# A change to a kernel

A Trainium2 kernel in Tile for eight cores. Each change is traced through the code before it is run; then its result is given, and at the end why.

## The inputs

From the reference program:

~~~python
D_MODEL = 1024
BATCH = 1
SEQ = 256
DEPTH = 1
DEC_BATCH = 1
DEC_SEQ = 1024
PAST_LEN = 128
N_ATTN_HEADS = 8
N_KV_HEADS = 2
ATTN_HEAD_DIM = 64
WINDOW = 128
ATTN_BLOCK = 128
ROPE_THETA = 10000.0
N_GLA_HEADS = 4
GLA_KEY_DIM = 64
GLA_VALUE_DIM = 128
GLA_GATE_RANK = 16
GLA_GATE_NORMALIZER = 16.0
GLA_CHUNK = 64
D_FF = 2816
EPS = 1e-6
ATTN_Q = N_ATTN_HEADS * ATTN_HEAD_DIM
ATTN_KV = N_KV_HEADS * ATTN_HEAD_DIM
GLA_QK = N_GLA_HEADS * GLA_KEY_DIM
GLA_V = N_GLA_HEADS * GLA_VALUE_DIM
MIX_WIDTH = ATTN_Q + GLA_V
IN_SPLIT_OFFSETS = [ATTN_Q, ATTN_Q + ATTN_KV, ATTN_Q + 2 * ATTN_KV, ATTN_Q + 2 * ATTN_KV + GLA_QK, ATTN_Q + 2 * ATTN_KV + 2 * GLA_QK, ATTN_Q + 2 * ATTN_KV + 2 * GLA_QK + GLA_V, ATTN_Q + 2 * ATTN_KV + 2 * GLA_QK + 2 * GLA_V, ATTN_Q + 2 * ATTN_KV + 2 * GLA_QK + 2 * GLA_V + GLA_GATE_RANK]
IN_PROJ_WIDTH = ATTN_Q + 2 * ATTN_KV + 2 * GLA_QK + 2 * GLA_V + 2 * GLA_GATE_RANK
kernel_name = 'hymba_swa_gla_macaron_encoder'
def setup_float32(seed: int = 0) -> dict:
    key = jax.random.key(0)
    ks = jax.random.split(key, 24)
    f32 = jnp.float32
    def w(k, shape, fan_in):
        return jax.random.normal(k, shape, f32) * (fan_in ** -0.5)
    def gain(k, shape):
        return 1.0 + 0.01 * jax.random.normal(k, shape, f32)
    return {
        'x_prompt': jax.random.normal(ks[0], (BATCH, SEQ, D_MODEL), f32),
        'x_sample': jax.random.normal(ks[1], (DEC_BATCH, DEC_SEQ, D_MODEL), f32),
        'norm_ffn1': gain(ks[2], (DEPTH, D_MODEL)),
        'w_ffn1_gate': w(ks[3], (DEPTH, D_MODEL, D_FF), D_MODEL),
        'w_ffn1_up': w(ks[4], (DEPTH, D_MODEL, D_FF), D_MODEL),
        'w_ffn1_down': w(ks[5], (DEPTH, D_FF, D_MODEL), D_FF),
        'norm_mix': gain(ks[6], (DEPTH, D_MODEL)),
        'w_in': w(ks[7], (DEPTH, D_MODEL, IN_PROJ_WIDTH), D_MODEL),
        'attn_sink': 0.5 * jax.random.normal(ks[8], (DEPTH, N_ATTN_HEADS), f32),
        'w_gla_decay_fwd': w(ks[9], (DEPTH, GLA_GATE_RANK, GLA_QK), GLA_GATE_RANK),
        'b_gla_decay_fwd': 0.1 * jax.random.normal(ks[10], (DEPTH, GLA_QK), f32),
        'w_gla_decay_bwd': w(ks[11], (DEPTH, GLA_GATE_RANK, GLA_QK), GLA_GATE_RANK),
        'b_gla_decay_bwd': 0.1 * jax.random.normal(ks[12], (DEPTH, GLA_QK), f32),
        'gla_out_norm': gain(ks[13], (DEPTH, GLA_VALUE_DIM)),
        'w_out': w(ks[14], (DEPTH, MIX_WIDTH, D_MODEL), MIX_WIDTH),
        'norm_ffn2': gain(ks[15], (DEPTH, D_MODEL)),
        'w_ffn2_gate': w(ks[16], (DEPTH, D_MODEL, D_FF), D_MODEL),
        'w_ffn2_up': w(ks[17], (DEPTH, D_MODEL, D_FF), D_MODEL),
        'w_ffn2_down': w(ks[18], (DEPTH, D_FF, D_MODEL), D_FF),
        'norm_final': gain(ks[19], (D_MODEL,)),
    }
def setup_float32(seed=0):
    import zlib
    import numpy as np
    out = dict(_drawn_inputs(seed))
    spreads = {}
    factors = {'norm_ffn1': 8.0,
     'norm_mix': 6.739,
     'attn_sink': 8.0,
     'b_gla_decay_fwd': 4.622,
     'b_gla_decay_bwd': 4.784,
     'gla_out_norm': 8.0,
     'norm_ffn2': 8.0,
     'norm_final': 5.676}
    for name, (base, spread) in spreads.items():
        noise = np.random.default_rng([zlib.crc32(name.encode()), seed]).standard_normal(out[name].shape)
        drawn = base * np.exp(spread * noise) if base else spread * noise
        out[name] = __import__('jax').numpy.asarray(drawn.astype(out[name].dtype))
    for name, factor in factors.items():
        out[name] = (out[name] * factor).astype(out[name].dtype)
    return out
def setup_inputs():
    return {k: jnp.asarray(v).astype(jnp.bfloat16) for k, v in setup_float32(0).items()}
~~~

## The kernel

This version passes the check below. Parts that the changes do not touch are left out, as marked.

~~~python
from contextlib import ExitStack
import numpy as np
import ml_dtypes
from concourse import bass, mybir
from concourse.libnrt import (
    PhysicalAddress,
    get_dma_mask_from_physical,
    logical_to_physical_core_id,
)
BF = mybir.dt.bfloat16
F32 = mybir.dt.float32
I32 = mybir.dt.int32
AF = mybir.ActivationFunctionType
OP = mybir.AluOpType
PE = mybir.EngineType.PE
ACT = mybir.EngineType.Activation
SP = mybir.EngineType.SP
POOL = mybir.EngineType.Pool
NT = 320
ARMS = 128
EPS = 1e-6
SUBS = ((128, 192), (0, 128))
BLK = ((0, 128), (128, 128), (256, 64))
# ... lines 24 to 72 left out
    cst = np.zeros((128, 128 * 10), np.float32)
# ... lines 74 to 83 left out
    up, vp = np.arange(64)[:, None], np.arange(64)[None, :]
# ... lines 85 to 95 left out
NWARM = 24
def kernel(tc, ins, outs):
    nc = tc.nc
    V, S, G, T, D = nc.vector, nc.scalar, nc.gpsimd, nc.tensor, nc.sync
    tabs = {k: nc.inline_tensor(a, name="tab_" + k) for k, a in _tables().items()}
    pid = D.partition_id()
    par = pid % 2
    def arm_peer(arm, lg):
        pp = logical_to_physical_core_id(lg, arm.node_id_4, trn_type="TRN2")
        pa = PhysicalAddress.from_phys(pp)
        mask = get_dma_mask_from_physical(arm.pa.phys, pp)
        return dict(pid=pa.pnc, routing_id=pa.rid, dma_engine_mask=mask)
    def incs(arm, src, dst):
        a = logical_to_physical_core_id(src, arm.node_id_4, trn_type="TRN2")
        b = logical_to_physical_core_id(dst, arm.node_id_4, trn_type="TRN2")
        return bin(get_dma_mask_from_physical(a, b)).count("1")
    with ExitStack() as es:
# ... lines 113 to 116 left out
        def bank(name, dt=F32):
            return pb.tile([128, 512 if dt == F32 else 1024], dt, name=name, tag="b")
        def dbank(name):
            return pg.tile([128, 2, 512], F32, name=name, tag="gu")
# ... lines 121 to 123 left out
        def st(shape, dt, name, tag=None, til=None):
            a, b = ph[0], ph[0] if til is None else til
            size = int(np.prod(shape[1:])) * (4 if dt == F32 else 2)
            size = -(-size // 32) * 32
            if tag in tags:
                off = tags[tag]
            else:
                off = 0
                for o, e in sorted((o, e) for o, e, x, y in placed if x <= b and a <= y):
                    if off + size <= o:
                        break
                    off = max(off, e)
                if tag:
                    tags[tag] = off
            placed.append((off, off + size, a, b))
            return sb.tile(shape, dt, name=name, tag=name, offset=off)
        def wt(shape, dt, name, tag):
            return wk.tile(shape, dt, name=name, tag=tag)
        last_mm = [None]
        def keep(t, n):
            for i in range(n):
                T.matmul(t[:, 1, 320:512], lhsT=ones[:], rhs=xm[:, i % 8, 0:192], start=True, stop=True)
        def mm(out, lhsT, rhs, start, stop):
            last_mm[0] = T.matmul(out, lhsT=lhsT, rhs=rhs, start=start, stop=stop)
        def bc(ap, n):
            return ap.unsqueeze(1).to_broadcast([ap.shape[0], n, ap.shape[1]])
        r1 = st([128, 8, NT], BF, "r1", til=9)
        r2 = [st([128, 4, 192], BF, "r2_0", til=9), st([128, 4, 192], BF, "r2_1", til=9), st([128, 8, 128], BF, "r2_2", til=9)]
        r3 = [st([128, 4, 192], BF, f"r3_{i}", til=9) for i in range(2)]
        YP = ((0, 512), (512, 384), (896, 128))
        r3e = [st([128, w], BF, f"r3e_{i}", til=9) for i, (_, w) in enumerate(YP)]
# ... lines 155 to 159 left out
        fb = [None, st([128, 4, 1024], BF, "fb1", til=9), st([128, 2, 1024], BF, "fb2", til=9)]
        shared = [r1, rk, rvf, gr, *r2, *r3, *r3e, *fb0, *fb[1:]]
        cc = es.enter_context(
            tc.collective(replica_groups=[list(range(8))], shared_outs=[t[:] for t in shared], sems=24)
        )
        sems = list(cc.sems)
        def pair_send(dst, src):
            sem = sems.pop()
            for arm in tc.SwitchCoreId([POOL], n=128):
                peer = dict(
                    pid=arm.pa.pnc ^ 1,
                    routing_id=arm.pa.rid,
                    dma_engine_mask=get_dma_mask_from_physical(arm.pa.phys, arm.pa.phys ^ 1),
                )
                cc.remote_dma(dst, src, remote_sem=sem, **peer)
            return lambda: cc.wait_inc(sem, 16, acquire=[dst])
        es.enter_context(tc.manual_schedule(engines={PE, ACT, SP, POOL}))
        xs = [st([128, 1024], BF, f"xs{b}") for b in range(2)]
        xp = st([64, 1024], BF, "xp")
        cst = st([128, 1280], BF, "cst", til=9)
        idt = st([128, 128], BF, "idt", til=9)
        ident = idt[:]
        grow1 = st([8, 128], BF, "grow1")
        grow = st([25, 128], BF, "grow")
        def rows8(nm):
            return ins[nm][:].flatten().rearrange("(a b) -> a b", b=128)
        ones = st([128, 128], BF, "ones", til=9)
        V.memset(ones[:], 1.0)
        D.dma_start(out=xs[0][:], in_=ins["x_sample"][0, 0:128, :])
        S.dma_start(out=idt[:], in_=tabs["cst"][:, 0:128])
        D.dma_start(out=xs[1][:], in_=ins["x_sample"][0, 128:256, :])
        S.dma_start(out=grow1[:], in_=rows8("norm_ffn1"))
        S.dma_start(out=xp[:], in_=ins["x_prompt"][0, :, :])
        S.preload_act_table_set("natural_log_exp_and_others")
        FC = ((0, 2), (2, 4), (4, 6), (6, 8), (8, 10), (10, 11))
        def make_gu(i, til):
            wg, wu, loads = [], [], []
            for c, (a, b) in enumerate(FC):
                for lst, nm in ((wg, "gate"), (wu, "up")):
                    lst.append(st([128, 8, (b - a) * 128], BF, f"w{i}{nm}{c}", tag=f"w{nm}{c}", til=til))
            for c, (a, b) in enumerate(FC):
                for lst, nm in ((wg, "gate"), (wu, "up")):
                    src = ins[f"w_ffn{i}_{nm}"][0].rearrange("(k p) f -> p k f", p=128)
                    for kh in range(2 if i == 2 and b - a == 2 else 1):
                        ks = slice(4 * kh, 4 * kh + 4) if i == 2 and b - a == 2 else slice(0, 8)
                        loads.append((lst[c][:, ks, :], src[:, ks, a * 128 : b * 128]))
            def gate(k, f):
                c = [j for j, (a, b) in enumerate(FC) if a <= f < b][0]
                o = (f - FC[c][0]) * 128
                return wg[c][:, k, o : o + 128], wu[c][:, k, o : o + 128]
            return gate, loads
        def make_d(i, til):
            wd = [st([128, 1024], BF, f"w{i}d{k}", til=til) for k in range(11)]
            loads = [(wd[k][:], ins[f"w_ffn{i}_down"][0, k * 128 : k * 128 + 128, :]) for k in range(11)]
            return wd, loads
        gate1, lg1 = make_gu(1, 9)
        wd1, ld1 = make_d(1, 2)
        for o, i in lg1[:2]:
            D.dma_start(out=o, in_=i)
        eps = st([128, 1], F32, "eps", til=9)
        V.memset(eps[:], EPS)
        ln8 = st([128, 1], F32, "ln8", til=9)
        V.memset(ln8[:], float(np.log(0.125)))
        rope = st([128, 2, NT], BF, "rope", til=9)
        amask = st([128, 704], BF, "amask", til=9)
        gm = st([128, 6], F32, "gm", til=9)
        wdec = st([128, 256], BF, "wdec", til=9)
        sinkb = st([128, 10], BF, "sinkb", til=9)
# ... lines 228 to 248 left out
        D.dma_start(out=cst[:, 128:1280], in_=tabs["cst"][:, 128:1280])
        for i, nm in enumerate(("norm_mix", "norm_ffn2", "norm_final")):
            D.dma_start(out=grow[8 * i : 8 * i + 8, :], in_=rows8(nm))
        D.dma_start(out=grow[24:25, :], in_=ins["gla_out_norm"][:, :])
# ... lines 253 to 257 left out
        WK, WKS, WV, WGQ, WGK, WQ, WGG = 32, 160, 288, 608, 736, 864, 1120
        D.dma_start(out=win[:, :, 0:32], in_=w_in[:, :, 2304:2336])
        D.dma_start(out=win[:, :, 32:96], in_=w_in[:, :, bass.ds(par * 64 + 512, 64)])
        D.dma_start(out=win[:, :, WQ : WQ + 256], in_=w_in[:, :, bass.ds(par * 256, 256)])
        G.tensor_copy(out=win[:, :, 96:160], in_=win[:, :, 32:96])
# ... lines 263 to 265 left out
        wout = st([128, 4, 1024], BF, "wout", til=4)
# ... lines 267 to 277 left out
        def pump(n):
            for o, i in late[:n]:
                d = D.dma_start(out=o, in_=i)
                tc.add_manual_dep(
                    d.ins,
                    last_mm[0].ins.name,
                    mybir.DependencyInfo(mybir.DependencyClass.Sync, mybir.DependencyReason.DATA),
                    reason="paced weight load",
                )
            del late[:n]
# ... lines 288 to 292 left out
        xq = st([128, 8, NT], BF, "xq", til=1)
        warm = dbank("warm")
        def warmup(n):
            for i in range(n):
                T.matmul(warm[:, i % 2, 0:128], lhsT=ones[:], rhs=ones[:], start=True, stop=True)
        warmup(NWARM)
        tps = [bank("tp", BF) for mi in range(4)]
        tvs = [tp[:, 0 : 2 * NT].rearrange("p (a t) -> p a t", a=2) for tp in tps]
        gps = dbank("gps")
        for src, o, n in ((xs[0], 0, 128), (xs[1], 128, 128), (xp, 256, 64)):
            for m in range(8):
                T.transpose(tvs[m // 2][:, m % 2, o : o + n], src[:, 128 * m : 128 * m + 128], ident[0:n, 0:n])
            warmup(8 if o == 256 else 4)
            if o == 128:
                mm(gps[:, 0, 0:8], grow1[:], ident[0:8, 0:8], True, True)
                V.tensor_copy(out=gain1[:], in_=gps[:, 0, 0:8])
        for mi in range(4):
            for j in range(2):
                m = 2 * mi + j
                if mi == 1:
                    S.activation(xg[:, m, :], tvs[mi][:, j, :], AF.Copy, scale=gffn1[:, m : m + 1])
                else:
                    V.tensor_scalar(out=xg[:, m, :], in0=tvs[mi][:, j, :], scalar1=gffn1[:, m : m + 1], scalar2=None, op0=OP.mult)
            if mi:
                S.activation(xq[:, m - 1 : m + 1, :], tvs[mi][:], AF.Square)
        for mi in range(4):
            m = 2 * mi
            V.tensor_copy(out=xT[:, m : m + 2, :], in_=tvs[mi][:])
            if mi == 0:
                V.tensor_tensor(out=xq[:, m : m + 2, :], in0=xT[:, m : m + 2, :], in1=xT[:, m : m + 2, :], op=OP.mult)
        def rstat(ss, n, name, scale):
            ln = wt([128, NT], F32, "ln", "t1")
            S.activation(ln[:, 0:n], ss, AF.Ln, bias=eps[:], scale=scale)
            r = st([128, n], F32, name, til=ph[0] + (ph[0] == 3))
            S.activation(r[:], ln[:, 0:n], AF.Exp, scale=-0.5)
            return r
        ph[0] = 1
        h1 = st([128, 11, NT], BF, "h1", til=2)
        def gu1(gu, f, w):
            for k in range(8):
                mm(gu[:, w, 0:NT], gate1(k, f)[w], xg[:, k, :], k == 0, k == 7)
        def act1(gu, f):
            tmp = wt([128, 2, NT], BF, "gutmp", "t1")
            V.tensor_tensor(out=tmp[:], in0=gu[:, :, 0:NT], in1=bc(R1[:], 2), op=OP.mult)
            sl = wt([128, NT], BF, "slt", "t2")
            S.activation(sl[:], tmp[:, 0, :], AF.Silu)
            V.tensor_tensor(out=h1[:, f, :], in0=tmp[:, 1, :], in1=sl[:], op=OP.mult)
# ... lines 340 to 365 left out
        xmq = st([128, 8, NT], BF, "xmq", til=3)
        gate2, lg2 = make_gu(2, 9)
        late.extend(lg2)
        def down1(dn, m, ks):
            for k in ks:
                mm(dn[:, 0:NT], wd1[k][:, 128 * m : 128 * m + 128], h1[:, k, :], k == 0, k == 10)
                if m in (2, 4) and k == 4:
                    pump(2)
        def down1_out(dn, m):
            S.activation(s1[:, m, :], dn[:, 0:NT], AF.Copy, scale=0.5)
            V.scalar_tensor_tensor(
                out=x1[:, m, :], in0=dn[:, 0:NT], scalar=0.5, in1=xT[:, m, :], op0=OP.mult, op1=OP.add
            )
        def recv1(a, b):
            for m in range(a, b):
                V.tensor_tensor(out=x1[:, m, :], in0=x1[:, m, :], in1=r1[:, m, :], op=OP.add)
                if m not in XA:
                    V.tensor_scalar(out=xm[:, m, :], in0=x1[:, m, :], scalar1=gmix[:, m : m + 1], scalar2=None, op0=OP.mult)
        XA = ()
        def sq1(a, b):
            for m in range(a, b):
                if m in XA:
                    S.activation(xm[:, m, :], x1[:, m, :], AF.Copy, scale=gmix[:, m : m + 1])
                S.activation(xmq[:, m, :], x1[:, m, :], AF.Square)
        PIECES = ((0, 2), (2, 4), (4, 6), (6, 7), (7, 8))
# ... lines 391 to 393 left out
        for m in range(2):
            down1(dns[m], m, range(10, 11))
            down1_out(dns[m], m)
        waits = [pair_send(r1[:, 0:2, :], s1[:, 0:2, :])]
        for pi, (a, b) in enumerate(PIECES[1:], 1):
            for m in range(a, b):
                dn = bank("dn")
                down1(dn, m, range(11))
                down1_out(dn, m)
            waits.append(pair_send(r1[:, a:b, :], s1[:, a:b, :]))
            waits[pi - 1]()
            recv1(*PIECES[pi - 1])
            sq1(*PIECES[pi - 1])
        waits[4]()
        recv1(*PIECES[4])
        sq1(*PIECES[4])
# ... lines 410 to 418 left out
        amp = st([128, 4, 64], BF, "amp")
# ... lines 420 to 427 left out
        R = rstat(ss[:, 0:NT], NT, "Rm", 1.0 / 1024)
        V.tensor_tensor(out=rT[0:32, :], in0=pr[0:32, 0:NT], in1=R[0:32, :], op=OP.mult)
        csR = st([128, 2, NT], BF, "csR")
        V.tensor_tensor(out=csR[:], in0=rope[:], in1=bc(R[:], 2), op=OP.mult)
        kt = wt([128, 2, NT], BF, "kt", "t1")
        V.tensor_tensor(out=kt[:], in0=dk[:, :, 0:NT], in1=csR[:], op=OP.mult)
        kr = st([128, NT], BF, "kr")
        V.tensor_tensor(out=kr[:], in0=kt[:, 0, :], in1=kt[:, 1, :], op=OP.add)
        def ring(dst, src):
            sem = sems.pop()
            for arm in tc.SwitchCoreId([POOL], n=ARMS):
                lg = arm.logical
                base, r = lg - lg % 8, lg % 8
                g, p = r // 2, r % 2
                for j in range(3):
                    cc.remote_dma(dst[:, j, :], src[:], remote_sem=sem, **arm_peer(arm, base + 2 * ((g + 3 - j) % 4) + p))
                tot = sum(incs(arm, base + 2 * ((g + j) % 4) + p, lg) for j in (1, 2, 3))
                cc.wait_inc(sem, tot, acquire=[dst[:]])
        ring(rk, kr)
        pump(1)
# ... lines 448 to 452 left out
        def kpiece(b, j):
            i = b - 1 + j
            if i < 0:
                return rk[:, 2, 128:256], rv[2][:, 64:128]
            if i > 1:
                return rk[:, 0, 0:128], rv[0][:, 0:64]
            return kr[:, 128 * i : 128 * i + 128], va[:, i, :]
        JO = (0, 2, 1)
        def scores(b, hs):
            us_ = []
            for h in hs:
                e64 = slice(64 * (h % 2), 64 * (h % 2) + 64)
                sp = bank("sp")
                mm(sp[:, 0:256], ident, amask[:, 256 * b : 256 * b + 256], True, False)
                mm(sp[:, 384:385], ident, sinkb[:, h : h + 1], False, False)
                order = [1, 2, 0] if b == 0 else [0, 1, 2]
                for x, j in enumerate(order):
                    mm(
                        sp[:, 128 * JO[j] : 128 * JO[j] + 128], qr[e64, h // 2, 128 * b : 128 * b + 128], kpiece(b, j)[0][e64, :],
                        False, x == 2,
                    )
                us_.append((4 * b + h, sp))
            return us_
        def pscores():
# ... lines 477 to 487 left out
            return us_
        def smax(units, w):
            for u, sp in units:
                V.tensor_reduce(out=nm[:, u : u + 1], in_=sp[:, 0 : w + 1], axis=mybir.AxisListType.X, op=OP.max, negate=True)
        def sexp(units, w):
            ps = []
            for u, sp in units:
                p_ = st([128, 386], BF, f"p_{u}", tag=f"p_{u % 4}{u // 8}")
                S.activation(p_[:, 0 : w + 1], sp[:, 0 : w + 1], AF.Exp, bias=nm[:, u : u + 1], accum_out=den[:, u : u + 1])
                ps.append((u, p_))
            return ps
        def snorm(ps, eng=V):
            u0, u1 = ps[0][0], ps[-1][0] + 1
            V.reciprocal(rden[:, u0:u1], den[:, u0:u1])
            out = []
            for u, p_ in ps:
                rd = st([128, 128], BF, f"rd_{u}", tag=f"rd_{u % 4}{u // 8}")
                eng.tensor_scalar(out=rd[:], in0=ident, scalar1=rden[:, u : u + 1], scalar2=None, op0=OP.mult)
                out.append((p_, rd))
            return out
        def probs(b, hs, ps):
            pts = []
            for h, (p_, rd) in zip(hs, ps):
                tp = bank("ptp")
                for j in range(3):
                    mm(tp[:, 128 * j : 128 * j + 128], p_[:, 128 * JO[j] : 128 * JO[j] + 128], rd[:], True, True)
                pt = st([128, 384], BF, f"pt{b}{h}", tag=f"pt{h}")
                if h % 2 != b:
                    S.copy(out=pt[:], in_=tp[:, 0:384])
                else:
                    V.tensor_copy(out=pt[:], in_=tp[:, 0:384])
                pts.append(pt)
            return pts
        def attend(b, pts):
            for h in range(4):
                e, hp = h % 2, h // 2
                for j in range(3):
                    mm(
                        oT[64 * e : 64 * e + 64, hp, 128 * b : 128 * b + 128], kpiece(b, j)[1],
                        pts[h][:, 128 * j : 128 * j + 128], j == 0, j == 2,
                    )
            (V.tensor_copy if b else S.copy)(out=oma[:, :, 128 * b : 128 * b + 128], in_=oT[:, :, 128 * b : 128 * b + 128])
# ... lines 530 to 543 left out
        def pattend(pts):
            for hp in range(2):
                for e in range(2):
                    for s in range(4):
                        vv = va[0:64, 2, :] if s == 0 else rv[s - 1][0:64, 128:192]
                        mm(
                            oT[64 * e : 64 * e + 64, hp, 256:320], vv, pts[hp][:, 128 * s + 64 * e : 128 * s + 64 * e + 64], s == 0, s == 3
                        )
            V.tensor_copy(out=oma[:, :, 256:320], in_=oT[:, :, 256:320])
        dq = dbank("dq")
        def qproj(j):
            for k in range(8):
                mm(dq[:, j, 0:NT], win[:, k, WQ + 128 * j : WQ + 128 * j + 128], xm[:, k, :], k == 0, k == 7)
        qproj(0)
        pump(1)
        sn = bank("sn")
        for i, (o, n) in enumerate(BLK):
            for k in range(8):
                mm(sn[0:n, i : i + 1], xmq[:, k, o : o + n], ones[:, 0:1], k == 0, k == 7)
        z01, z2 = bank("z01"), bank("z2")
        for i, (o, n) in enumerate(BLK):
            dst = z01[:, 256 * i : 256 * i + 256] if i < 2 else z2[0:64, 0:256]
            mm(dst, rT[:, o : o + n], wdec[:], True, True)
        qproj(1)
        pump(1)
        la = st([128, 3, 256], BF, "la")
        zz = ((z01, 0, 128, 512), (z2, 2, 64, 256))
# ... lines 571 to 580 left out
            )
        qraw = st([128, 2, NT], BF, "qraw")
        S.activation(qraw[:], dq[:, :, 0:NT], AF.Copy, scale=0.125)
        qc = st([128, 2, NT], BF, "qc")
        G.tensor_tensor(out=qc[:], in0=qraw[:], in1=bc(csR[:, 0, :], 2), op=OP.mult)
        rn = st([128, 3], F32, "rn")
        for c, n in ((slice(0, 2), 128), (slice(2, 3), 64)):
            S.activation(rn[0:n, c], sn[0:n, c], AF.Ln, bias=eps[0:n], scale=1.0 / 1024)
            S.activation(rn[0:n, c], rn[0:n, c], AF.Exp, scale=-0.5)
        dg = dbank("dg")
        for j, w in ((0, WGQ), (1, WGK)):
            for k in range(8):
                mm(dg[:, j, 0:NT], win[:, k, w : w + 128], xm[:, k, :], k == 0, k == 7)
            pump(1)
        gqk = st([128, 2, NT], BF, "gqk")
        V.tensor_tensor(out=gqk[:], in0=dg[:, :, 0:NT], in1=bc(R[:], 2), op=OP.mult)
        def vblock(i):
            o, n = BLK[i]
            dvi = bank("dvi")
            for k in range(8):
                mm(dvi[0:n, 0:320], xm[:, k, o : o + n], win[:, k, WV : WV + 320], k == 0, k == 7)
            return dvi
        def vout(i, dvi):
            n = BLK[i][1]
            S.activation(gv[0:n, i, :], dvi[0:n, 64:320], AF.Copy, scale=rn[0:n, i : i + 1])
            V.tensor_scalar(out=va[0:n, i, :], in0=dvi[0:n, 0:64], scalar1=rn[0:n, i : i + 1], scalar2=None, op0=OP.mult)
# ... lines 607 to 627 left out
        V.tensor_tensor(out=dt_[:], in0=scv[:, :, :, 0], in1=scv[:, :, :, 1], op=OP.mult)
        gsd = vxf[:, 96:100].rearrange("p (a b) -> p a b", b=2)
        V.tensor_tensor(out=gsd[:, :, 0:1], in0=dt_[:, :, 0:1], in1=dt_[:, :, 1:2], op=OP.mult)
        V.tensor_copy(out=gsd[:, :, 1:2], in_=dt_[:, :, 2:3])
        ke = st([128, 2, NT], BF, "ke")
        V.tensor_tensor(out=ke[:], in0=bc(gqk[:, 1, :], 2), in1=e2[:], op=OP.mult)
# ... lines 634 to 644 left out
        qe = st([128, 2, NT], BF, "qe")
        V.tensor_tensor(out=qe[:], in0=bc(gqk[:, 0, :], 2), in1=e1[:], op=OP.mult)
        qs = wt([128, 2, NT], BF, "qs", "t1")
        V.tensor_tensor(out=qs[:], in0=qp[:, :, 0:NT], in1=bc(csR[:, 1, :], 2), op=OP.mult)
        qr = st([128, 2, NT], BF, "qr")
        V.tensor_tensor(out=qr[:], in0=qc[:], in1=qs[:], op=OP.add)
# ... lines 651 to 662 left out
        S.copy(out=kn[:, 0:4, :].rearrange("p a b -> p (a b)"), in_=ktp[0][:])
        V.tensor_copy(out=kn[:, 4:6, :].rearrange("p a b -> p (a b)"), in_=ktp[1][:, 0:256])
        V.tensor_copy(out=kn[0:64, 6:8, :].rearrange("p a b -> p (a b)"), in_=ktp[1][0:64, 256:512])
        dgg = dbank("dgg")
        def ggproj(j):
            for k in range(8):
                mm(dgg[:, j, 0:NT], win[:, k, WGG + 128 * j : WGG + 128 * j + 128], xm[:, k, :], k == 0, k == 7)
        ggproj(0)
        pump(2)
        C = st([128, 4, 3], F32, "C")
# ... lines 673 to 690 left out
        V.tensor_tensor(out=kd[:, 0:1], in0=sc[:, 0, 2:3], in1=dt_[:, 0, 0:1], op=OP.mult)
        V.tensor_tensor(out=kd[:, 1:2], in0=sc[:, 1, 1:2], in1=dt_[:, 1, 1:2], op=OP.mult)
        us, up = bank("us"), bank("up")
        def ustate(dst, parts):
            for h in range(2):
                for x, (c, i) in enumerate(parts):
                    n = BLK[i][1]
                    mm(
                        dst[64 * h : 64 * h + 64, :], kn[0:n, c, 64 * h : 64 * h + 64],
                        gv[0:n, i, 128 * h : 128 * h + 128], x == 0, x == len(parts) - 1,
                    )
        ustate(us[:, 0:128], ((4, 0), (2, 1)))
        ustate(us[:, 256:384], ((5, 1), (1, 0)))
        ustate(us[:, 128:256], ((6, 2),))
        ustate(us[:, 384:512], ((7, 2),))
        ustate(up[:, 0:128], ((0, 0),))
        ustate(up[:, 128:256], ((3, 1),))
        gs = st([128, 512], BF, "gs")
        S.copy(out=gs[:], in_=us[:])
        ring(gr, gs)
        Us = st([128, 2, 128], F32, "Us")
        S.activation(Us[:, 0, :], up[:, 0:128], AF.Copy, scale=sc[:, 0, 2:3])
        S.activation(Us[:, 1, :], up[:, 128:256], AF.Copy, scale=sc[:, 1, 1:2])
        ggproj(1)
        keep(dgg, 4)
        pump(1)
        ggr = st([128, 2, NT], BF, "ggr")
        V.tensor_tensor(out=ggr[:], in0=dgg[:, :, 0:NT], in1=bc(R[:], 2), op=OP.mult)
        sg = st([128, 2, NT], BF, "sg")
        gt = st([128, 2, NT], F32, "gt", tag="gt")
        gtb = st([128, 2, NT], BF, "gtb", tag="gtb")
        gmask = bc(cst[:, 1024:1280], 2)
        am = [st([128, 4, 128], BF, f"am{h}") for h in range(2)]
        aps = [bank("ap"), bank("ap")]
        for h in range(2):
            for i in range(2):
                for d in range(2):
                    c = (2 * i + d) * 128
                    o = 128 * i
                    mm(
                        aps[h][:, c : c + 128], ke[64 * h : 64 * h + 64, d, o : o + 128], qe[64 * h : 64 * h + 64, d, o : o + 128], True, True
                    )
        def amask_mul(h):
            V.tensor_tensor(
                out=am[h][:].rearrange("p (a b) c -> p a (b c)", a=2),
                in0=aps[h][:].rearrange("p (a c) -> p a c", a=2), in1=gmask, op=OP.mult,
            )
        app = dbank("app")
        for h in range(2):
            h64 = slice(64 * h, 64 * h + 64)
            for d in range(2):
                mm(app[0:64, h, 64 * d : 64 * d + 64], ke[h64, d, 256:320], qe[h64, d, 256:320], True, True)
        sc1 = scores(1, (0, 1))
        for h in range(2):
            smax(sc1[h : h + 1], 384)
            amask_mul(h)
        e1a = sexp(sc1, 384)
        pump(2)
        V.tensor_scalar(out=sg[:], in0=ggr[:], scalar1=-60.0, scalar2=None, op0=OP.max)
        S.activation(gt[:], sg[:], AF.Exp, scale=-1.0)
        sc1 = scores(1, (2, 3))
        smax(sc1, 384)
        e1a += sexp(sc1, 384)
        pump(2)
        for d in range(2):
            V.tensor_tensor(
                out=amp[0:64].rearrange("p (h d) c -> p h d c", d=2)[:, :, d, :],
                in0=app[0:64, :, 64 * d : 64 * d + 64],
                in1=bc(cst[0:64, 1024 + 128 * d : 1088 + 128 * d], 2),
                op=OP.mult,
            )
        ps1 = snorm(e1a, G)
        og = dbank("og")
        keep(og, 5)
        sin = [bank("sina"), bank("sinb")]
        for c in range(4):
            for j in range(3):
                dst = sin[c % 2][:, 128 * (c // 2) : 128 * (c // 2) + 128]
                mm(dst, diag[:, c, j, :], gr[:, j, 128 * c : 128 * c + 128], j == 0, j == 2)
        SS = {}
# ... lines 771 to 785 left out
        V.tensor_tensor(out=sg[:], in0=ggr[:], in1=gtb[:], op=OP.mult)
# ... lines 787 to 806 left out
        V.scalar_tensor_tensor(out=gt2[:], in0=og[:, :, 0:NT], scalar=ggla, in1=sg[:], op0=OP.mult, op1=OP.mult)
# ... lines 808 to 818 left out
        V.tensor_tensor(out=omg[:], in0=gt2[:], in1=gln[:], op=OP.mult)
# ... lines 820 to 836 left out
        x2, xf, xfq = [], [], []
        for si, (o, n) in enumerate(SUBS):
            x2.append(x1[:, :, o : o + n])
            xf.append(st([128, 8, n], BF, f"xf_{si}", til=9))
            xfq.append(st([128, 8, n], BF, f"xfq_{si}", til=9))
        s2 = [st([128, 8, n], BF, f"s2_{i}") for i, (_, n) in enumerate(SUBS)]
        xb2 = st([128, 8, 128], BF, "xb2", til=9)
        omix = [oma[:, 0], oma[:, 1], omg[:, 0], omg[:, 1]]
        def oproj(si, bank_ap, ms):
            o, n = SUBS[si]
            for x, m in enumerate(ms):
                dst = bank_ap[:, x * n : x * n + n]
                for k in (2, 3, 0, 1):
                    mm(dst, wout[:, k, 128 * m : 128 * m + 128], omix[k][:, o : o + n], x == 0 and k == 2, k == 1 and x == len(ms) - 1)
            return ms, bank_ap[:, 0 : len(ms) * n].rearrange("p (m t) -> p m t", t=n)
        def oev(si, part):
            ms, ov = part
            sl_ = slice(ms[0], ms[-1] + 1)
            S.copy(out=s2[si][:, sl_, :], in_=ov)
        def oadd(si, part):
            ms, ov = part
            sl_ = slice(ms[0], ms[-1] + 1)
            V.tensor_tensor(out=x2[si][:, sl_, :], in0=ov, in1=x2[si][:, sl_, :], op=OP.add)
        def orecv(si, parts, r):
            base = parts[0][0][0]
            for ms, ov in parts:
                sl_ = slice(ms[0], ms[-1] + 1)
                V.tensor_tensor(out=x2[si][:, sl_, :], in0=x2[si][:, sl_, :], in1=r[:, ms[0] - base : ms[-1] + 1 - base, :], op=OP.add)
                for m in ms:
                    if m % 2 == 0:
                        V.tensor_scalar(out=xf[si][:, m, :], in0=x2[si][:, m, :], scalar1=gffn2[:, m : m + 1], scalar2=None, op0=OP.mult)
                    else:
                        S.activation(xf[si][:, m, :], x2[si][:, m, :], AF.Copy, scale=gffn2[:, m : m + 1])
        ps0 = snorm(e0a)
        da = dbank("opa")
        pa_ = [oproj(0, da[:, 0, :], (0, 1)), oproj(0, da[:, 1, :], (2, 3))]
        for p_ in pa_:
            oev(0, p_)
        wa = pair_send(r2[0][:], s2[0][:, 0:4, :])
        pt0 = probs(0, (0, 1, 2, 3), ps0)
        pb_ = [oproj(0, bank("op_"), (4, 5)), oproj(0, bank("op_"), (6, 7))]
        for p_ in pb_:
            oev(0, p_)
        wb = pair_send(r2[1][:], s2[0][:, 4:8, :])
        attend(0, pt0)
        for p_ in pa_:
            oadd(0, p_)
        wa()
        orecv(0, pa_, r2[0])
        for p_ in pb_:
            oadd(0, p_)
        pc_ = [oproj(1, bank("op_"), (0, 1, 2, 3)), oproj(1, bank("op_"), (4, 5, 6, 7))]
        oev(1, pc_[0])
        wb()
        orecv(0, pb_, r2[1])
        oev(1, pc_[1])
        wc = pair_send(r2[2][:], s2[1][:])
        for p_ in pc_:
            oadd(1, p_)
        ph[0] = 5
        h2 = [st([128, 11, n], BF, f"h2_{si}") for si, (_, n) in enumerate(SUBS)]
        R2 = [None, None]
        def stat2(si):
            n = SUBS[si][1]
            for m0 in range(0, 8, 4):
                S.activation(xfq[si][:, m0 : m0 + 4, :], x2[si][:, m0 : m0 + 4, :], AF.Square)
            ss = bank("ss3")
            for k in range(8):
                mm(ss[:, 0:n], ones[:], xfq[si][:, k, :], k == 0, k == 7)
            R2[si] = rstat(ss[:, 0:n], n, f"R2_{si}", 1.0 / 1024)
        def gu2(si, f0, nf):
            n = SUBS[si][1]
            gu = dbank("gu2")
            for w in range(2):
                for f in range(f0, f0 + nf):
                    for k in range(8):
                        mm(gu[:, w, (f - f0) * n : (f - f0) * n + n], gate2(k, f)[w], xf[si][:, k, :], k == 0, k == 7)
            return gu
        def act2(si, f0, nf, gu):
            n = SUBS[si][1]
            tmp = wt([128, 2, 512], BF, "gutmp2", "t1")
            V.tensor_tensor(
                out=tmp[:, :, 0 : nf * n].rearrange("p w (f t) -> p w f t", t=n),
                in0=gu[:, :, 0 : nf * n].rearrange("p w (f t) -> p w f t", t=n),
                in1=R2[si][:].unsqueeze(1).unsqueeze(1).to_broadcast([128, 2, nf, n]),
                op=OP.mult,
            )
            sl = wt([128, 512], BF, "slt2", "t2")
            S.activation(sl[:, 0 : nf * n], tmp[:, 0, 0 : nf * n], AF.Silu)
            V.tensor_tensor(
                out=h2[si][:, f0 : f0 + nf, :].rearrange("p f t -> p (f t)"), in0=tmp[:, 1, 0 : nf * n], in1=sl[:, 0 : nf * n], op=OP.mult
            )
        pump(len(late) - 11)
        tiles0 = [(f, min(2, 11 - f)) for f in range(0, 11, 2)]
        g0 = gu2(0, *tiles0[0])
        pump(1)
        stat2(0)
        wc()
        orecv(1, pc_, r2[2])
        V.tensor_copy(out=xb2[:], in_=x2[1])
        g1 = gu2(0, *tiles0[1])
        pump(2)
        stat2(1)
        S.preload_act_table_set("silu_and_others")
        act2(0, *tiles0[0], g0)
        act2(0, *tiles0[1], g1)
        for t in tiles0[2:]:
            act2(0, *t, gu2(0, *t))
            pump(2)
        act2(1, 0, 2, gu2(1, 0, 2))
        s3 = [st([128, 8, 192], BF, "s3_0"), st([128, 1024], BF, "s3_1")]
        y0 = st([128, 8, 192], BF, "y0")
        y0q = st([128, 8, 192], BF, "y0q")
        def yrecv(m0):
            waits[5 + m0 // 4]()
            V.tensor_tensor(out=y0[:, m0 : m0 + 4, :], in0=x2[0][:, m0 : m0 + 4, :], in1=r3[m0 // 4][:], op=OP.add)
            S.activation(y0q[:, m0 : m0 + 4, :], y0[:, m0 : m0 + 4, :], AF.Square)
        for m0 in range(0, 8, 4):
            for ma in (m0, m0 + 2):
# ... lines 956 to 964 left out
                if ma == 4:
                    yrecv(0)
            waits.append(pair_send(r3[m0 // 4][:], s3[0][:, m0 : m0 + 4, :]))
        g1 = gu2(1, 2, 3)
        yrecv(4)
        ssn = st([128, 8], F32, "ssn")
        V.memset(ssn[:], 1.0)
        rr = st([128, 4], F32, "rr")
        sqj = st([128, 512], BF, "sqj")
        ssy = bank("ssy")
        yts = []
        OB = ((1, 0, 128), (2, 128, 64))
        for i, o, n in OB:
            for m in range(8):
                mm(ssy[0:n, i : i + 1], y0q[:, m, o : o + n], ones[:, 0:1], m == 0, m == 7)
        for i, o, n in OB:
            yt = bank("yt", BF)
            for m in range(8):
                T.transpose(yt[0:n, 128 * m : 128 * m + 128], y0[:, m, o : o + n], ident)
            yts.append(yt)
        col = {}
        for i, o, n in OB:
            col[i] = [st([128, 1], F32, f"n{c}{i}") for c in range(3)], st([128, 1], I32, f"ni{i}")
        for i, o, n in OB:
            (nv_, nh, na), ni = col[i]
            V.tensor_scalar(out=nv_[0:n], in0=ssy[0:n, i : i + 1], scalar1=1.0 / 1024, scalar2=EPS, op0=OP.mult, op1=OP.add)
            V.tensor_scalar(out=ni[0:n], in0=nv_[0:n].bitcast(I32), scalar1=1, scalar2=None, op0=OP.arith_shift_right)
            V.tensor_scalar(out=ni[0:n], in0=ni[0:n], scalar1=-1, scalar2=0x5F3759DF, op0=OP.mult, op1=OP.add)
# ... lines 993 to 999 left out
        def gather(parts, late_=False):
            js = [(sems.pop(), *p) for p in parts]
            for arm in tc.SwitchCoreId([POOL, SP], n=ARMS):
# ... lines 1003 to 1010 left out
                if r == 0:
                    for sem, buf, yo, n, sl, dsts in js:
                        cc.wait_inc(sem, sum(incs(arm, base + c, base) for c in range(8)), acquire=[buf[:]])
                        for dst, src in dsts:
                            D.dma_start(out=dst, in_=src)
# ... lines 1016 to 1038 left out
        for i, (c0, w) in enumerate(YP):
            ye = bank("ye")
            yes.append(ye)
            for k in range(11):
                mm(ye[:, 0:w], h2[1][:, k, :], wd2[k][:, c0 : c0 + w], k == 0, k == 10)
                if k == 0:
                    for m in range(w // 128):
                        mm(ye[:, 128 * m : 128 * m + 128], xb2[:, c0 // 128 + m, :], ident, False, False)
            S.activation(s3[1][:, c0 : c0 + w], ye[:, 0:w], AF.Copy, scale=0.5)
            waits.append(pair_send(r3e[i][:], s3[1][:, c0 : c0 + w]))
        bsum = st([128, 1], F32, "bsum")
        for i, (c0, w) in enumerate(YP):
            waits[7 + i]()
            cs = slice(c0, c0 + w)
            V.scalar_tensor_tensor(out=y1[:, cs], in0=yes[i][:, 0:w], scalar=0.5, in1=r3e[i][:], op0=OP.mult, op1=OP.add)
            S.activation(sqj[:, 0:w], y1[:, cs], AF.Square, accum_out=ssn[:, i : i + 1])
            if i == 1:
# ... lines 1056 to 1060 left out
        V.tensor_scalar(out=yo0[:, 0:512], in0=yg[:, 0:512], scalar1=rr[:, 0:1], scalar2=None, op0=OP.mult)
# ... lines 1062 to 1065 left out
~~~

## The check

Each version is built for the chip and then run in the instruction-level simulator with its race detector on. The run must end, and the outputs must be finite and agree with the reference within bounds. A version can fail by a data race, a semaphore race, a deadlock, NaN or inf, wrong values, a read of memory that it has not written, or a refusal by the build. The simulator fills memory that was never written with NaN and refuses most reads of bytes that still belong to an earlier tile. Tile gives a tile its slot at its first write; tiles of one tag take their slots in the order in which the code first writes them, while other ready work may be reordered; a deadlock over slots is found when the kernel is built. The race detector takes semaphore waits and drains, with what follows from them, as order. Queue order serves between TensorE's matmuls and transposes, except in the row-tile case below; on another engine it does not order a compute instruction's write after an earlier compute instruction's read, whatever the distance. It also counts as data races, when nothing orders them, two engines on one PSUM bank and 32-partition quadrant, reads included; two matmuls from different row tiles of one tiling mode into one bank and quadrant; and two Pool instructions in which different Q7 cores both read or both write the same 16 partitions, the cores being counted from each operand's start partition. A wait on an engine's compute instruction covers its earlier compute instructions. Most reads of SBUF or PSUM bytes last written under another tensor's name are refused, padding included.

## Change 1, to the kernel above

~~~diff
--- before.py
+++ after.py
@@ -163,16 +163,19 @@
             tc.collective(replica_groups=[list(range(8))], shared_outs=[t[:] for t in shared], sems=24)
         )
         sems = list(cc.sems)
-        def pair_send(dst, src):
-            sem = sems.pop()
-            for arm in tc.SwitchCoreId([POOL], n=128):
+        def pair_sends(pairs):
+            js = [(sems.pop(), dst, src) for dst, src in pairs]
+            for arm in tc.SwitchCoreId([POOL], n=ARMS):
                 peer = dict(
                     pid=arm.pa.pnc ^ 1,
                     routing_id=arm.pa.rid,
                     dma_engine_mask=get_dma_mask_from_physical(arm.pa.phys, arm.pa.phys ^ 1),
                 )
-                cc.remote_dma(dst, src, remote_sem=sem, **peer)
-            return lambda: cc.wait_inc(sem, 16, acquire=[dst])
+                for sem, dst, src in js:
+                    cc.remote_dma(dst, src, remote_sem=sem, **peer)
+            return [lambda sem=sem, dst=dst: cc.wait_inc(sem, 16, acquire=[dst]) for sem, dst, src in js]
+        def pair_send(dst, src):
+            return pair_sends([(dst, src)])[0]
         es.enter_context(tc.manual_schedule(engines={PE, ACT, SP, POOL}))
         xs = [st([128, 1024], BF, f"xs{b}") for b in range(2)]
         xp = st([64, 1024], BF, "xp")
@@ -187,9 +190,9 @@
         V.memset(ones[:], 1.0)
         D.dma_start(out=xs[0][:], in_=ins["x_sample"][0, 0:128, :])
         S.dma_start(out=idt[:], in_=tabs["cst"][:, 0:128])
-        D.dma_start(out=xs[1][:], in_=ins["x_sample"][0, 128:256, :])
-        S.dma_start(out=grow1[:], in_=rows8("norm_ffn1"))
-        S.dma_start(out=xp[:], in_=ins["x_prompt"][0, :, :])
+        G.dma_start(out=grow1[:], in_=rows8("norm_ffn1"))
+        D.dma_start(out=xp[:], in_=ins["x_prompt"][0, :, :])
+        S.dma_start(out=xs[1][:], in_=ins["x_sample"][0, 128:256, :])
         S.preload_act_table_set("natural_log_exp_and_others")
         FC = ((0, 2), (2, 4), (4, 6), (6, 8), (8, 10), (10, 11))
         def make_gu(i, til):
@@ -218,6 +221,8 @@
             D.dma_start(out=o, in_=i)
         eps = st([128, 1], F32, "eps", til=9)
         V.memset(eps[:], EPS)
+        one = st([128, 1], F32, "one", til=9)
+        V.memset(one[:], 1.0)
         ln8 = st([128, 1], F32, "ln8", til=9)
         V.memset(ln8[:], float(np.log(0.125)))
         rope = st([128, 2, NT], BF, "rope", til=9)
@@ -299,13 +304,13 @@
         tps = [bank("tp", BF) for mi in range(4)]
         tvs = [tp[:, 0 : 2 * NT].rearrange("p (a t) -> p a t", a=2) for tp in tps]
         gps = dbank("gps")
-        for src, o, n in ((xs[0], 0, 128), (xs[1], 128, 128), (xp, 256, 64)):
+        for src, o, n in ((xs[0], 0, 128), (xp, 256, 64), (xs[1], 128, 128)):
             for m in range(8):
                 T.transpose(tvs[m // 2][:, m % 2, o : o + n], src[:, 128 * m : 128 * m + 128], ident[0:n, 0:n])
-            warmup(8 if o == 256 else 4)
-            if o == 128:
+            if o == 256:
                 mm(gps[:, 0, 0:8], grow1[:], ident[0:8, 0:8], True, True)
                 V.tensor_copy(out=gain1[:], in_=gps[:, 0, 0:8])
+        warmup(6)
         for mi in range(4):
             for j in range(2):
                 m = 2 * mi + j
@@ -558,8 +563,7 @@
         pump(1)
         sn = bank("sn")
         for i, (o, n) in enumerate(BLK):
-            for k in range(8):
-                mm(sn[0:n, i : i + 1], xmq[:, k, o : o + n], ones[:, 0:1], k == 0, k == 7)
+            mm(sn[0:n, i : i + 1], R[0:1, o : o + n], one[0:1, 0:1], True, True)
         z01, z2 = bank("z01"), bank("z2")
         for i, (o, n) in enumerate(BLK):
             dst = z01[:, 256 * i : 256 * i + 256] if i < 2 else z2[0:64, 0:256]
@@ -584,9 +588,8 @@
         qc = st([128, 2, NT], BF, "qc")
         G.tensor_tensor(out=qc[:], in0=qraw[:], in1=bc(csR[:, 0, :], 2), op=OP.mult)
         rn = st([128, 3], F32, "rn")
-        for c, n in ((slice(0, 2), 128), (slice(2, 3), 64)):
-            S.activation(rn[0:n, c], sn[0:n, c], AF.Ln, bias=eps[0:n], scale=1.0 / 1024)
-            S.activation(rn[0:n, c], rn[0:n, c], AF.Exp, scale=-0.5)
+        V.tensor_copy(out=rn[:, 0:2], in_=sn[:, 0:2])
+        V.tensor_copy(out=rn[0:64, 2:3], in_=sn[0:64, 2:3])
         dg = dbank("dg")
         for j, w in ((0, WGQ), (1, WGK)):
             for k in range(8):
@@ -705,12 +708,24 @@
         ustate(us[:, 384:512], ((7, 2),))
         ustate(up[:, 0:128], ((0, 0),))
         ustate(up[:, 128:256], ((3, 1),))
+        app = up[0:64, 256:512].rearrange("p (h c) -> p h c", h=2)
+        for h in range(2):
+            h64 = slice(64 * h, 64 * h + 64)
+            for d in range(2):
+                mm(app[:, h, 64 * d : 64 * d + 64], ke[h64, d, 256:320], qe[h64, d, 256:320], True, True)
         gs = st([128, 512], BF, "gs")
         S.copy(out=gs[:], in_=us[:])
         ring(gr, gs)
         Us = st([128, 2, 128], F32, "Us")
         S.activation(Us[:, 0, :], up[:, 0:128], AF.Copy, scale=sc[:, 0, 2:3])
         S.activation(Us[:, 1, :], up[:, 128:256], AF.Copy, scale=sc[:, 1, 1:2])
+        for d in range(2):
+            V.tensor_tensor(
+                out=amp[0:64].rearrange("p (h d) c -> p h d c", d=2)[:, :, d, :],
+                in0=app[:, :, 64 * d : 64 * d + 64],
+                in1=bc(cst[0:64, 1024 + 128 * d : 1088 + 128 * d], 2),
+                op=OP.mult,
+            )
         ggproj(1)
         keep(dgg, 4)
         pump(1)
@@ -721,29 +736,22 @@
         gtb = st([128, 2, NT], BF, "gtb", tag="gtb")
         gmask = bc(cst[:, 1024:1280], 2)
         am = [st([128, 4, 128], BF, f"am{h}") for h in range(2)]
-        aps = [bank("ap"), bank("ap")]
+        aps = dbank("ap")
         for h in range(2):
             for i in range(2):
                 for d in range(2):
                     c = (2 * i + d) * 128
                     o = 128 * i
                     mm(
-                        aps[h][:, c : c + 128], ke[64 * h : 64 * h + 64, d, o : o + 128], qe[64 * h : 64 * h + 64, d, o : o + 128], True, True
+                        aps[:, h, c : c + 128], ke[64 * h : 64 * h + 64, d, o : o + 128], qe[64 * h : 64 * h + 64, d, o : o + 128], True, True
                     )
         def amask_mul(h):
             V.tensor_tensor(
                 out=am[h][:].rearrange("p (a b) c -> p a (b c)", a=2),
-                in0=aps[h][:].rearrange("p (a c) -> p a c", a=2), in1=gmask, op=OP.mult,
+                in0=aps[:, h, :].rearrange("p (a c) -> p a c", a=2), in1=gmask, op=OP.mult,
             )
-        app = dbank("app")
-        for h in range(2):
-            h64 = slice(64 * h, 64 * h + 64)
-            for d in range(2):
-                mm(app[0:64, h, 64 * d : 64 * d + 64], ke[h64, d, 256:320], qe[h64, d, 256:320], True, True)
         sc1 = scores(1, (0, 1))
-        for h in range(2):
-            smax(sc1[h : h + 1], 384)
-            amask_mul(h)
+        smax(sc1, 384)
         e1a = sexp(sc1, 384)
         pump(2)
         V.tensor_scalar(out=sg[:], in0=ggr[:], scalar1=-60.0, scalar2=None, op0=OP.max)
@@ -751,14 +759,9 @@
         sc1 = scores(1, (2, 3))
         smax(sc1, 384)
         e1a += sexp(sc1, 384)
+        amask_mul(0)
+        amask_mul(1)
         pump(2)
-        for d in range(2):
-            V.tensor_tensor(
-                out=amp[0:64].rearrange("p (h d) c -> p h d c", d=2)[:, :, d, :],
-                in0=app[0:64, :, 64 * d : 64 * d + 64],
-                in1=bc(cst[0:64, 1024 + 128 * d : 1088 + 128 * d], 2),
-                op=OP.mult,
-            )
         ps1 = snorm(e1a, G)
         og = dbank("og")
         keep(og, 5)
@@ -842,13 +845,17 @@
         s2 = [st([128, 8, n], BF, f"s2_{i}") for i, (_, n) in enumerate(SUBS)]
         xb2 = st([128, 8, 128], BF, "xb2", til=9)
         omix = [oma[:, 0], oma[:, 1], omg[:, 0], omg[:, 1]]
-        def oproj(si, bank_ap, ms):
+        def oproj(si, items):
             o, n = SUBS[si]
-            for x, m in enumerate(ms):
-                dst = bank_ap[:, x * n : x * n + n]
-                for k in (2, 3, 0, 1):
-                    mm(dst, wout[:, k, 128 * m : 128 * m + 128], omix[k][:, o : o + n], x == 0 and k == 2, k == 1 and x == len(ms) - 1)
-            return ms, bank_ap[:, 0 : len(ms) * n].rearrange("p (m t) -> p m t", t=n)
+            for ks in ((2, 3), (0, 1)):
+                for bank_ap, ms in items:
+                    for x, m in enumerate(ms):
+                        for k in ks:
+                            mm(
+                                bank_ap[:, x * n : x * n + n], wout[:, k, 128 * m : 128 * m + 128], omix[k][:, o : o + n],
+                                x == 0 and k == 2, k == 1 and x == len(ms) - 1,
+                            )
+            return [(ms, b_[:, 0 : len(ms) * n].rearrange("p (m t) -> p m t", t=n)) for b_, ms in items]
         def oev(si, part):
             ms, ov = part
             sl_ = slice(ms[0], ms[-1] + 1)
@@ -869,12 +876,12 @@
                         S.activation(xf[si][:, m, :], x2[si][:, m, :], AF.Copy, scale=gffn2[:, m : m + 1])
         ps0 = snorm(e0a)
         da = dbank("opa")
-        pa_ = [oproj(0, da[:, 0, :], (0, 1)), oproj(0, da[:, 1, :], (2, 3))]
+        pa_ = oproj(0, [(da[:, 0, :], (0, 1)), (da[:, 1, :], (2, 3))])
         for p_ in pa_:
             oev(0, p_)
         wa = pair_send(r2[0][:], s2[0][:, 0:4, :])
         pt0 = probs(0, (0, 1, 2, 3), ps0)
-        pb_ = [oproj(0, bank("op_"), (4, 5)), oproj(0, bank("op_"), (6, 7))]
+        pb_ = oproj(0, [(bank("op_"), (4, 5))]) + oproj(0, [(bank("op_"), (6, 7))])
         for p_ in pb_:
             oev(0, p_)
         wb = pair_send(r2[1][:], s2[0][:, 4:8, :])
@@ -885,7 +892,7 @@
         orecv(0, pa_, r2[0])
         for p_ in pb_:
             oadd(0, p_)
-        pc_ = [oproj(1, bank("op_"), (0, 1, 2, 3)), oproj(1, bank("op_"), (4, 5, 6, 7))]
+        pc_ = oproj(1, [(bank("op_"), (0, 1, 2, 3)), (bank("op_"), (4, 5, 6, 7))])
         oev(1, pc_[0])
         wb()
         orecv(0, pb_, r2[1])
@@ -929,13 +936,13 @@
         pump(len(late) - 11)
         tiles0 = [(f, min(2, 11 - f)) for f in range(0, 11, 2)]
         g0 = gu2(0, *tiles0[0])
-        pump(1)
+        pump(3)
         stat2(0)
         wc()
         orecv(1, pc_, r2[2])
         V.tensor_copy(out=xb2[:], in_=x2[1])
         g1 = gu2(0, *tiles0[1])
-        pump(2)
+        pump(3)
         stat2(1)
         S.preload_act_table_set("silu_and_others")
         act2(0, *tiles0[0], g0)
@@ -975,13 +982,14 @@
         yts = []
         OB = ((1, 0, 128), (2, 128, 64))
         for i, o, n in OB:
-            for m in range(8):
-                mm(ssy[0:n, i : i + 1], y0q[:, m, o : o + n], ones[:, 0:1], m == 0, m == 7)
-        for i, o, n in OB:
             yt = bank("yt", BF)
             for m in range(8):
                 T.transpose(yt[0:n, 128 * m : 128 * m + 128], y0[:, m, o : o + n], ident)
             yts.append(yt)
+            if i == 1:
+                for i_, o_, n_ in OB:
+                    for m in range(8):
+                        mm(ssy[0:n_, i_ : i_ + 1], y0q[:, m, o_ : o_ + n_], ones[:, 0:1], m == 0, m == 7)
         col = {}
         for i, o, n in OB:
             col[i] = [st([128, 1], F32, f"n{c}{i}") for c in range(3)], st([128, 1], I32, f"ni{i}")
@@ -1045,7 +1053,7 @@
                     for m in range(w // 128):
                         mm(ye[:, 128 * m : 128 * m + 128], xb2[:, c0 // 128 + m, :], ident, False, False)
             S.activation(s3[1][:, c0 : c0 + w], ye[:, 0:w], AF.Copy, scale=0.5)
-            waits.append(pair_send(r3e[i][:], s3[1][:, c0 : c0 + w]))
+        waits += pair_sends([(r3e[i][:], s3[1][:, c0 : c0 + w]) for i, (c0, w) in enumerate(YP)])
         bsum = st([128, 1], F32, "bsum")
         for i, (c0, w) in enumerate(YP):
             waits[7 + i]()
~~~

### Trace

1. Hunks in the diff's order.
 - `pair_sends`: a semaphore per pair, several `remote_dma` in one arm.
 - Start loads: `grow1` to Pool's queue, `xp` to SP's, `xs[1]` to ACT's.
 - New F32 tile `one` [128,1], 32 padded bytes.
 - Transpose order xs0, xp, xs1; one `warmup(6)`.
 - `sn`: K=1 matmuls of `R` by `one`; `rn` is copied from `sn`.
 - `app` moves from a `dbank` to `up[0:64, 256:512]`; its mask multiply moves up.
 - `aps` becomes one `dbank`; `amask_mul` runs later.
 - `oproj` interleaves items, k pairs (2,3) then (0,1).
 - `pump(1)`, `pump(2)` become `pump(3)` twice.
 - `ssy` matmuls follow the first `yt` transposes.
 - The three `r3e` sends are batched.

2. `pair_sends`. Can a lambda wait on the wrong semaphore? `lambda sem=sem, dst=dst` binds each trip's values. `pair_send` takes element [0] of a one-element list. `ARMS` is 128, the old n. Each job still pops one semaphore and waits for 16, and every core traces the same pops. Closed.

3. Start loads. Each destination is a whole tile with one DMA writer, and its readers (transposes, the `gps` matmul) take Tile's semaphores. None is a transposing DMA, so all three queues may carry them. Closed.

4. Transposes. `tvs` columns o:o+n are 0:128, 256:320, 128:256. All offsets and lengths are even, so each 2-byte pair fills one aligned word, which is the condition the Trainium skill gives for a PE transpose landing at its own addresses. A transpose clears written bits, but nothing accumulates in these banks. The xp transposes have K=64 and the others K=128; both start at row 0. Does `gain1` still get its value? `if o == 256` fires on the second trip and `grow1` has its own load. Closed.

5. `sn`. `mm(sn[0:n, i : i + 1], R[0:1, o : o + n], one[0:1, 0:1], True, True)`: K=1, M=128, 128, 64, N=1. Both operands are F32; `R` is allocated `[128, n], F32` in `rstat`, and `one` is memset before use. The output is R transposed into a column. `R` is (ss/1024+eps)^-0.5, exactly what the old Ln/Exp pair made from column sums of `xmq`, provided `ss` holds the same sum on each partition; the omitted lines make `ss`, but `R` is already used in that role for `rT` and `csR`. All three matmuls sit on row 0, one row tile. The copies read `sn[:, 0:2]` on 128 partitions and `sn[0:64, 2:3]`, just what was written, and `vout` reads `rn[0:n, i]` only. Closed.

6. `app` in `up`. Writers of the bank, in order: `ustate(up[:, 0:128], ((0, 0),))` and `ustate(up[:, 128:256], ((3, 1),))`, each K=128 with start and stop. Then four matmuls into `up[0:64, 256:512]`. Does `start=True` harm the U states? It clears bits, not data, and those groups are finished. Columns 256 to 511 fit the 512-column bank. That question closes.

7. Which array tiles do the four use? With `h64 = slice(64 * h, 64 * h + 64)`:
 - h=0, d=0: ke[0:64], qe[0:64], output up[0:64, 256:320]; row tile 0.
 - h=0, d=1: the same rows, output columns 320:384.
 - h=1, d=0: ke[64:128], qe[64:128], output columns 384:448; row tile 64.
 - h=1, d=1: rows 64:128, columns 448:512.
 All have K=64 and M=64, so one tiling mode, and all write partitions 0:64, quadrants 0 and 1. Is the bank the same? `up` is `bank("up")`, [128, 512] F32, 2 KiB: one bank. The old `app[0:64, h, ...]` was in a [128, 2, 512] `dbank`, where h chose the bank, so the row tiles had a bank each.

8. Does anything order h=0, d=1 before h=1, d=0? They follow each other on TensorE with no wait between; queue order does not serve across row tiles. The Trainium skill's PSUM page says different row tiles may not access one bank at the same time, that software must synchronize them, and that such writes raise a collision or give wrong sums. Disjoint columns do not help, since the rule goes by bank and quadrant. Tile gives two TensorE instructions queue order only. This is a race on every schedule. By contrast, `scores` puts each head in its own `sp` bank, and its identity matmul has K=128, another mode.

9. Readers of `up`: ACT reads columns 0:256 for `Us`, VectorE reads 256:512 for `amp`. Two engines share a bank, but `app` is a view of the tile `up`, so Tile's bank tracking serializes them. Closed.

10. `aps` as a `dbank`: h=0 writes bank 0 and h=1 bank 1, so the row tiles stay apart here. Slots of "gu": `aps` stands where `app` stood, between `dgg` and `og`. Both `amask_mul` calls precede `og` in code and need only `aps` and `gmask`. Tag "b" loses two `ap` tiles; `us` and `up` get all their readers before the `sp` tiles. Closed.

11. `oproj`. For da[:,0], ms (0,1), n=192: x=0, k=2 starts and clears the bank; x=1, k=2 has no start and overwrites on clear bits. The second pass k=0,1 adds to both. Widths are 384 and 512 columns. Only one start per bank. Closed.

12. `pump`: 11 loads remain; 3+3 leaves 5, then four tiles take 2, 2, 1, 0. Slicing past the end is harmless and all loads go out. `ssy` takes its slot at its first write, now between the two `yt` tiles, with the same operands. Batched sends: `s3[1]` is fully written first, and `waits[7 + i]` still matches 5+2 earlier entries plus i. Closed.

13. Ranking: the only fault found is step 8, certain on every schedule, at the step from h=0 to h=1 of the `app` matmuls in bank `up`. The forecast is that the race detector reports a PSUM conflict between two row tiles.

Verdict before the run: it fails with a data race (chance of passing: 4 in 100).

### Result

The version failed with a data race.

~~~text
concourse.bass_interp.WorkerRaceCondition: Worker process crashed during simulation: 1 (exit code 1), 2 (exit code 1), 3 (exit code 1), 4 (exit code 1), 5 (exit code 1), 6 (exit code 1), 7 (exit code 1), 8 (exit code 1)
Worker 1 raised bass_rust.PsumBankConflict: PSUM bank conflict (core 0): PE WRITE(up_2667) and the earlier PE WRITE(up_2667) both use PSUM bank 4, partitions 0-31, and nothing orders them: the earlier instruction is PE instruction #937 and engine PE is only synchronized with PE instructions through #885. PSUM collision: two Tensor Engine matmuls from different row tiles (stationary operands at SBUF partitions 0 and 64, tiling mode 64x64) write the same PSUM bank quadrant (partitions 0-63 and 0-63) without ordering. The PE array runs different row tiles of one tiling mode concurrently; on trn2  [cut]
Prior Instruction I-2685 :  PE Matmult out=[dt.float32@up_2667_set+320:[[512, 64], [1, 64]]] in=[dt.bfloat16@qe_2074_set+576:[[640, 64], [1, 64]], dt.bfloat16@ke_2060_set+576:[[640, 64], [1, 64]]] start_tensor_calc=True stop_tensor_calc=True tile_size=(64, 64) tile_position=(0, 0) ldweights=False  layer=timed_kernel
Current Instruction I-2686 :  PE Matmult out=[dt.float32@up_2667_set+384:[[512, 64], [1, 64]]] in=[dt.bfloat16@qe_2074_set+41216:[[640, 64], [1, 64]], dt.bfloat16@ke_2060_set+41216:[[640, 64], [1, 64]]] start_tensor_calc=True stop_tensor_calc=True tile_size=(64, 64) tile_position=(64, 0) ldweights=False  layer=timed_kernel
Prior Instruction Traceback:
File "kernel.py", line 715, in kernel
mm(app[:, h, 64 * d : 64 * d + 64], ke[h64, d, 256:320], qe[h64, d, 256:320], True, True)
File "kernel.py", line 147, in mm
last_mm[0] = T.matmul(out, lhsT=lhsT, rhs=rhs, start=start, stop=stop)
~~~

## Trying a fix

Step 8 found it: instructions I-2685 and I-2686, writing `up_2667` at columns 320 and 384 from tile positions (0, 0) and (64, 0), are its h=0, d=1 and h=1, d=0. A repair must give each h its own bank; the spare columns of `dgg` do, without another slot.

~~~diff
--- before.py
+++ after.py
@@ -709,5 +709,5 @@
         ustate(up[:, 0:128], ((0, 0),))
         ustate(up[:, 128:256], ((3, 1),))
-        app = up[0:64, 256:512].rearrange("p (h c) -> p h c", h=2)
+        app = dgg[0:64, :, 320:448]
         for h in range(2):
             h64 = slice(64 * h, 64 * h + 64)
~~~

Row tile 0 now writes only bank 0 of `dgg` and row tile 64 only bank 1. `ggproj` uses columns 0:320, and its first group is finished, so cleared bits cost nothing. `ggproj(1)` and `keep(dgg, 4)` touch the same bank after `app` is read; Tile orders them, and the multiply needs nothing later from TensorE. No slot is added. The remaining risk is a fault elsewhere in change 1 that the conflict hid, likeliest in left-out lines. Chance of passing: 80 in 100.

The patched version passed the check.

The pass confirms that giving each h its own bank removes the conflict, with the other hunks in place; none was tested alone, and the patched version was not run on a chip. The patch cures the fault and keeps the earlier mask multiply. It gives up an overlap: `ggproj(1)` now waits for the `amp` multiply. "A repair must give each h its own bank" is too strong: separate quadrants or a semaphore wait also serve. No other printed place needs mending.

## Why change 1 failed

The rule that decides is in the PSUM page of the Trainium skill: different row tiles may not access one bank at the same time, and software must synchronize them. Before the change `dbank("app")`, [128, 2, 512] F32, protected these lines, since h chose the 2 KiB bank.

A chip would be harmed: on trn2 such writes were measured to raise collision errors at 4 or more fp32 columns per matmul, and these write 64.

The trace in hindsight. The forecast was right, by the true cause: steps 7 and 8 named the pair that the message prints.

Recounted: four `app` matmuls at columns 256, 320, 384 and 448; `pump` leaves 11 - 6 = 5, then its calls issue 2, 2, 1, 0.

The failing run settles step 8. Beyond the slots, which the build had passed, it did not judge steps 9 to 12. The patched version passed with the hunks of steps 10 to 12 in place, though none was run alone. Step 9's sharing of `up` by ACT and VectorE is gone from the patched version, so no run judged it to the end. Step 5 leaned on the left-out lines that make `ss`, and said so; the passing values agree with it.

To carry over. When matmuls whose operands start at different SBUF partitions (0 and 64 here) come to write one bank, as here by a move out of a two-bank tile, check whether row tiles of one tiling mode now write the same bank and quadrant with no wait between.
